# A change to a kernel

A Trainium2 kernel in raw Bass. Each change is traced through the code before it is run; then its result is given, and at the end why.

## The inputs

From the reference program:

~~~python
D_MODEL = 1024
BATCH = 1
SEQ = 512
DEPTH = 1
N_META = 16
BLOCK_Q = 128
EPS = 1e-6
NEG_INF = -1e30
SSM_WIDTH = D_MODEL // 2
SSM_GROUP = 16
SSM_GROUPS = SSM_WIDTH // SSM_GROUP
SSM_STATE = 64
DT_MIN = 1e-3
DT_MAX = 1e-1
ATT_HEADS = 4
QK_DIM = 64
V_DIM = 2 * QK_DIM
ATT_WIDTH = ATT_HEADS * V_DIM
QK_COLS = ATT_HEADS * 2 * QK_DIM
IN_COLS = SSM_WIDTH + 2 * QK_COLS + ATT_WIDTH + 2 * D_MODEL
SPLITS = (SSM_WIDTH,
          SSM_WIDTH + QK_COLS,
          SSM_WIDTH + 2 * QK_COLS,
          SSM_WIDTH + 2 * QK_COLS + ATT_WIDTH,
          SSM_WIDTH + 2 * QK_COLS + ATT_WIDTH + D_MODEL)
D_FF = ((8 * D_MODEL // 3 + 127) // 128) * 128
CONV_W = 3
DEPTH_2 = 2
CHUNK = 64
D_MIX = D_MODEL
GROUP_W = D_MIX // 4
NORM_EPS = 1e-6
MASK_VALUE = -1e30
GATE_FLOOR = 1e-20
A_KERNEL = 31
B_HEADS = 4
B_DK = GROUP_W // B_HEADS
B_DV = GROUP_W // B_HEADS
C_HEADS = 4
C_HEADDIM = GROUP_W // C_HEADS
C_GROUPS = 2
C_STATE = 128
C_CONV = 4
D_HEADS = 4
D_Q_RANK = 256
def setup_inputs(seed=0):
    out = dict(first_inputs(seed))
    for name, value in second_inputs(seed + 1).items():
        if name != "x":
            out[name + "_2"] = value
    return out
def setup_inputs(seed=0):
    import zlib
    import numpy as np
    out = dict(_drawn_inputs(seed))
    spreads = {}
    factors = {'ssm_a_re': 8.0,
     'ssm_a_im': 2.803,
     'ssm_log_dt': 2.808,
     'ssm_b_re': 3.942,
     'ssm_b_im': 3.935,
     'ssm_c_re': 3.981,
     'ssm_c_im': 3.941,
     'ssm_glu_b': 8.0,
     'q_norm_g': 4.218,
     'k_norm_g': 4.335,
     'subln_g': 3.981,
     'conv_b': 6.959,
     'post_norm_g_2': 3.042,
     'a_dw_b_2': 4.817,
     'a_ln_g_2': 8.0,
     'a_ln_b_2': 8.0,
     'a_pw_b_2': 5.95,
     'b_norm_g_2': 6.365,
     'c_norm_g_2': 3.848,
     'd_qa_g_2': 8.0,
     'd_kva_g_2': 8.0}
    for name, (base, spread) in spreads.items():
        noise = np.random.default_rng([zlib.crc32(name.encode()), seed]).standard_normal(out[name].shape)
        drawn = base * np.exp(spread * noise) if base else spread * noise
        out[name] = jnp.asarray(drawn.astype(out[name].dtype))
    for name, factor in factors.items():
        out[name] = (out[name] * factor).astype(out[name].dtype)
    return out
~~~

## The kernel

This version passes the check below. Parts that the changes do not touch are left out, as marked.

~~~python
from contextlib import ExitStack
import numpy as np
import concourse.bass as bass
from concourse import mybir
F32 = mybir.dt.float32
I32 = mybir.dt.int32
ACT = mybir.ActivationFunctionType
ALU = mybir.AluOpType
AX = mybir.AxisListType
P = 128
D = 1024
KD = D // P
# ... lines 13 to 20 left out
LAYERS = 2
NPROJ = 28
# ... lines 23 to 59 left out
NSW = 2048
# ... lines 61 to 64 left out
    order = [(0, x) for x in (0, 3, 1, 2, 4, 5, 6)] + [(1, x) for x in range(7)]
# ... lines 66 to 76 left out
READ = numbered([(i, x) for i in (0, 1) for x in (1, 2, 4, 5, 6)] + [(i, x) for i in (2, 3) for x in (1, 2, 5, 6)]
                + [(2, 4), (3, 4)] + [(i, x) for i in range(4, LAST) for x in (1, 2, 4, 5, 6) if (i, x) != EARLY] + [(LAST, x) for x in (1, 2, 5, 6, 4)])
# ... lines 79 to 83 left out
MIXED = (6, 8, 10, 12, 14, 16, 18, 20)
LATE = (22, 24, 26)
LATE_DST = {6: 8, 8: 0, 10: 2, 12: 4, 14: 10, 16: 12, 18: 14, 20: 20, 22: 26, 24: 24, 26: 22}
PAIRS = MIXED + LATE + (NPROJ, NPROJ + 2)
PRODUCTS = (0, 1, 2, 3, 5, 4, 6)
USE = {j: PRODUCTS for j in PAIRS}
# ... lines 90 to 95 left out
def place_of(j, x):
    return divmod(USE[j].index(x), 2)
def layer_loads():
    loads = []
    for j in range(NPROJ + KD):
        if j in PAIRS:
            loads += [(j, y) for y in range(4)]
        elif j - 1 not in PAIRS:
# ... lines 104 to 108 left out
NSUMS = LAYERS * (8 * len(PAIRS) + 2)
# ... lines 110 to 122 left out
    def __call__(self, name, add=1):
# ... lines 124 to 127 left out
def build(nc, a, out):
    with ExitStack() as ctx:
        def sb(name, shape, dt=F32):
            return ctx.enter_context(nc.sbuf_tensor(name, shape, dt))
        SEMS = {}
# ... lines 133 to 150 left out
        for name in ("par_in", "cst_in", "sc_far", "g_p", "ones_in", "eps_ready", "v_zero", "v_ready", "v_part", "o_turned", "v_fold", "s5_dt", "ys_gelu",
# ... lines 152 to 154 left out
                     "o_root", "o_norm", "glu_th", "ys_ready", "mix_ready", "h_ready", "ffc", "ffg", "small_in",
                     "b_tok", "a_sq", "gate_th", "c_th", "c_x", "c_acb", "c_cme", "d_root", "d_qe", "d_trig", "d_q",
                     "d_sc", "d_ex", "d_wt", "y_sq", "pos_in", "a_act", "a_dve", "a_mul", "b_act", "b_dve", "b_mul",
                     "b_zero", "c_act", "c_dve", "c_mul", "c_tok", "d_misc", "d_key", "d_mul", "d_tok", "d_tr", "g_used",
                     "par2_in", "w2_free", "x1_ready", "x2", "y_done", "dt_ready", "sq_sum", "y_sum", "sa_ready", "tb_ready", "snap", "ff_p", "ff_u", "n_read", "g_snap", "g_read", "g_c", "w_sums",
                     "late_copied", "late_added"):
            sem(name)
        ring = sb("ring", [P, WSLOTS, 1024])
        X = sb("X", [P, KD, T])
        HN = sb("HN", [P, KD, T])
        R = sb("R", [P, T])
        PJ = sb("PJ", [P, NPROJ, T])
        V = sb("V", [P, 5, 512])
        par1 = sb("params1", [P, NV1])
        cst = sb("consts", [P, NCC])
        SC = sb("SC", [P, NSC])
        def c(name, lo=0, n=None, rows=P):
            s, e = CC[name]
            return cst[0:rows, s + lo:e if n is None else s + lo + n]
# ... lines 174 to 271 left out
        SW = V[:].rearrange("p a b -> p (a b)")[:, 0:NSW]
        PAR2 = V[:].rearrange("p a b -> p (a b)")[:, NSW:NSW + LAYERS * NV2].rearrange("p (l c) -> p l c", l=LAYERS)
        def v2(l, name, k=0, m=1, rows=P):
            s_ = V2[name][0] + k
            return PAR2[0:rows, l, s_:s_ + m]
# ... lines 277 to 286 left out
        BS = SC[:, at[0]:at[0] + 2048].rearrange("p (h x q) -> p h x q", h=2, x=8)
# ... lines 288 to 341 left out
        LAYER0 = a["wst"].shape[0] - LAYERS * (NPROJ + KD)
        def ring_at(l, j, y=0):
            return (LAYER0 + NLOADS * l + LOAD_AT[j, y]) % WSLOTS
        def weight_blocks(l, j):
            w0, w1 = (a["wst"][LAYER0 + (NPROJ + KD) * l + j + x] for x in range(2))
            return w0[:, 0:512], w0[:, 512:1024], w1[:, 0:512], w1[:, 512:1024]
        def sum_block(l, j, x):
            y, z = place_of(j, x)
            return a["wsum"][l, PAIRS.index(j), y, :, 512 * z:512 * z + 512]
        def load_source(l, j, y):
            slot_ = a["wst"][LAYER0 + (NPROJ + KD) * l + j]
            if j not in PAIRS or USE[j][2 * y:2 * y + 2] == (0, 1):
                return slot_
            if y == 3:
                return weight_blocks(l, j)[3]
            return a["wsum"][l, PAIRS.index(j), y]
        def pair_block(l, j, x):
            y, z = place_of(j, x)
# ... lines 360 to 372 left out
        def _(sp):
# ... lines 374 to 378 left out
            def load(k, src=None):
                if k >= WSLOTS:
                    sp.wait_ge(*n(f"w_free{k % WSLOTS}"))
                src = w[k] if src is None else src
                sp.dma_start(ring[:, k % WSLOTS, 0:src.shape[1]], src).then_inc(SEMS[f"w_ready{k % WSLOTS}"], 16)
# ... lines 384 to 401 left out
            for l in range(LAYERS):
                for k, (j, y) in enumerate(LOADS):
                    if (j, y) == (PAIRS[0], 1):
                        sp.wait_ge(SEMS["w_sums"], 16 * (NSUMS // LAYERS) * (l + 1))
# ... lines 406 to 416 left out
            for h, q in enumerate(HE):
                for k0, k1 in EG[h]:
                    stored += 1
                    sp.wait_ge(SEMS["x2"], (LAYERS - 1) * 2 * KD + stored)
                    sp.dma_start(out[k0:k1, :, q].rearrange("a p c -> p a c"), XK[:, k0:k1, q]).then_inc(SEMS["out_done"], 16)
            sp.wait_ge(SEMS["out_done"], 16 * stored)
            sp.wait_ge(SEMS["x_again"], 16 * KD * (2 * LAYERS + 1))
        @block.tensor
        def _(pe):
# ... lines 426 to 453 left out
            for _ in range(3):
# ... lines 455 to 498 left out
            def warm(n_):
                for _ in range(n_):
# ... lines 501 to 703 left out
            pe.wait_ge(*n("o_norm"))
# ... lines 705 to 711 left out
            for i in range(2):
                for k in range(WSLOTS):
                    s = (2 + k) % 4
                    slot(s)
                    for x in range(2):
                        p = 2 * (k % 2) + x
                        put(p)
                        for h, q in enumerate(HQ):
                            for b in range(4):
                                src = PJ[:, (8 + b) if x == 0 else (4 + b), q]
                                if i == 0 and k == 0 and x == 1 and h == 0:
                                    pe.wait_ge(*n("o_turned"))
                                ins = mm(PS[p][:, h, 0:257], ring[:, s, (4 * x + b) * P:(4 * x + b) * P + P], src,
# ... lines 725 to 747 left out
            def product(i, x):
# ... lines 749 to 753 left out
                lo, hi = ([rows[:, r:r + 4, q] for q in half] for r in (0, 4))
                right = (lo[0], hi[0], TB[:, 1], TB[:, 0], hi[1], TB[:, 2], TB[:, 3])[x]
# ... lines 756 to 809 left out
            def down(g, xs):
# ... lines 811 to 821 left out
                for m in sorted({m for m, _ in steps}):
# ... lines 823 to 852 left out
            for l in range(LAYERS):
                def part(j, lo=0, hi=KD):
                    r, b = ring_at(l, j), in_bank(l, j)
                    if lo == 0:
                        slot(r)
                        take(b)
                    for i in range(lo, hi):
# ... lines 860 to 864 left out
                    if hi == KD:
# ... lines 866 to 869 left out
                def late(j, *products):
                    right = (HN[:, 0:4, HF[0]], HN[:, 4:8, HF[0]], SIDE[:, 1], SIDE[:, 0], HN[:, 4:8, HF[1]], SIDE[:, 2], SIDE[:, 3])
                    for x in products:
                        b = late_bank(l, j, x)
                        y, z = place_of(j, x)
                        if z == 0:
                            slot(ring_at(l, j, y))
                        if (j, x) == (PAIRS[0], 2):
# ... lines 878 to 892 left out
                def d_query(h):
                    x = (6, 7, 2, 3)[h]
                    take(x)
                    for b in range(2):
                        w0 = SWQ + (2 * h + b) * P
                        ins = mm(bank(x), SW[:, w0:w0 + P], CQ[:, b, :], start=(b == 0), stop=(b == 1))
                    ins.then_inc(SEMS[f"ba{x}"], 1)
                def d_keys(g):
                    for x in range(2):
                        take(4 + 2 * g + x)
                    for x in range(2):
                        b, hk = 4 + 2 * g + x, SWK + (2 * g + x) * 64
                        mm(bank(b)[64 * x:64 * x + 64], SW[:, hk:hk + 64], CK, start=True, stop=True).then_inc(SEMS[f"ba{b}"], 1)
                def d_values():
                    for x in range(2):
                        take(2 + x)
                        for t in (2 * x, 2 * x + 1):
                            ins = mm(bank(2 + x)[:, (t % 2) * 256:(t % 2) * 256 + 256], CK[:, t * P:t * P + P], SW[:, SWV:SWV + 256],
# ... lines 911 to 987 left out
                def b_out():
# ... lines 989 to 991 left out
                    for e in range(2):
                        pair = [(cc, (cc + e) % 2, slice(64 * ((cc + e) % 2), 64 * ((cc + e) % 2) + 64)) for cc in range(2)]
                        for t in range(4):
                            for cc, hh, rows in pair:
                                v0 = cc * P + 64 * hh
                                ins = mm(bank(6 + cc)[rows, t * P:t * P + P], VT[:, t, v0:v0 + 64], BS[:, hh, 4 * cc + t, :],
# ... lines 998 to 1022 left out
                def a_mix():
                    pe.wait_ge(*n("a_mul"))
                    for m in range(2):
                        take(6 + m)
                        for b in range(2):
                            o = SWP + (2 * m + b) * P
                            ins = mm(bank(6 + m), SW[:, o:o + P], CA[:, b, :], start=(b == 0), stop=(b == 1))
# ... lines 1030 to 1044 left out
                def c_turn(src, b0, who):
                    for x in range(2):
                        take(b0 + x)
                        for y in range(4):
                            t, cc = 2 * x + y // 2, y % 2
                            ins = nc.tensor.transpose(bank(b0 + x)[:, y * P:y * P + P], PJ2[:, src + cc, t * P:t * P + P], c("ident"))
# ... lines 1051 to 1091 left out
                def head(l, j, h, lo=0, hi=KD, first=False):
                    r = ring_at(l, j)
                    if lo == 0:
# ... lines 1095 to 1097 left out
                    for x in range(lo, hi):
# ... lines 1099 to 1103 left out
                    if hi == KD:
# ... lines 1105 to 1134 left out
                pe.wait_ge(*n("small_in", 16))
# ... lines 1136 to 1224 left out
                def out_pair(g, x):
                    j = NPROJ + 2 * g
                    right = (YLO[:, :, HF[0]], YHI[:, :, HF[0]], OSIDE[:, 1], OSIDE[:, 0], YHI[:, :, HF[1]], OSIDE[:, 2], OSIDE[:, 3])[x]
                    y, z = place_of(j, x)
# ... lines 1229 to 1245 left out
                HT = HF if l + 1 < LAYERS else HE
                def tail(i, h, lo=0, hi=KD):
                    r = ring_at(l, NPROJ + i)
                    q = HT[h]
                    if lo == 0:
# ... lines 1251 to 1253 left out
                    for x, src in enumerate((24, 25, 26, 27, 20, 21, 22, 23)):
                        if not lo <= x < hi:
                            continue
                        ins = mm(bank(out_bank(l, i))[:, 0:q.stop - q.start], ring[:, r, x * P:x * P + P], PJ2[:, src, q],
# ... lines 1258 to 1260 left out
                    if hi == KD:
# ... lines 1262 to 1288 left out
                if l + 1 < LAYERS:
                    pre_sum(0)
                tail(7, 1, 4, KD)
                if l + 1 < LAYERS:
# ... lines 1293 to 1303 left out
        def _(act):
# ... lines 1305 to 1314 left out
            def norm(src, ready, nb=2, width=H):
                log_exp()
                for k in range(KD):
                    ready(k)
                    af(HN[:, k, 0:nb * width], src[:, k, :], ACT.Square).then_inc(SEMS["sq_ready"], 1)
# ... lines 1320 to 1490 left out
            for _ in range(2):
# ... lines 1492 to 1545 left out
            def gelu():
                act.wait_ge(*n("ffc"))
                af(GL[:, :], CV[:, :], ACT.Gelu_apprx_tanh).then_inc(SEMS["ffg"], 1)
# ... lines 1549 to 1597 left out
            for l in range(LAYERS):
# ... lines 1599 to 1656 left out
                def b_rect(i):
                    m = 1 << i
                    act.wait_ge(SEMS["b_zero"], 1)
                    full(6)
                    full(7)
                    for b in range(P // (2 * m)):
                        r0 = 2 * m * b
                        ins = af(BS[r0:r0 + m, :, :, r0 + m:r0 + 2 * m],
# ... lines 1665 to 1843 left out
                for x in range(2):
                    rows = slice(64 * x, 64 * x + 64)
                    full(4 + x)
                    for cc in range(2):
                        src = slice(64 * ((x + cc) % 2), 64 * ((x + cc) % 2) + 64)
                        ins = af(RB[rows, cc, :], bank(4 + x)[src], ACT.Ln, bias=epsc[rows, 0:1], scale=1.0 / 64)
# ... lines 1850 to 1884 left out
                def out_square(i):
                    act.wait_ge(*n("late_added"))
                    af(PJ2[:, i, :], HNY[:, i, :], ACT.Square).then_inc(SEMS["y_sq"], 1)
                    if l + 1 == LAYERS:
                        af(HNY[:, i, :], HNY[:, i, :], ACT.Copy, scale=v2(l, "post", i))
                def evac_y(i, q):
                    b = out_bank(l, i)
                    full(b)
                    w = q.stop - q.start
                    af(PJ2[:, i, q], bank(b)[:, 0:w], ACT.Square).then_inc(SEMS["y_sq"], 1)
                    released(af(HNY[:, i, q], bank(b)[:, 0:w], ACT.Copy, scale=1.0 if l + 1 < LAYERS else v2(l, "post", i)), b)
                def half_root(b, q):
                    full(b)
                    released(af(R[:, q], bank(b)[:, 0:q.stop - q.start], ACT.Ln, bias=epsc[:, 0:1], scale=1.0 / D), b)
                    step(act.drain())
                    af(R[:, q], R[:, q], ACT.Exp, scale=-0.5).then_inc(SEMS["rms_root"], 1)
                def squares(k0, q):
                    for k in range(k0, k0 + 4):
                        act.wait_ge(*n("x2"))
                        af(HN[:, k, q], XK[:, k, q], ACT.Square).then_inc(SEMS["sq_ready"], 1)
                more = l + 1 < LAYERS
                HT = HF if more else HE
                for g, x in OUT_ORDER:
                    out_copied(g, x)
                    if (g, x) == (0, 0):
                        late_gate(26, HF[0])
                    if (g, x) == (0, 3):
                        log_exp()
                    if (g, x) in ((1, 1), (1, 2)):
                        out_square(x - 1)
                out_square(2)
                out_square(3)
                for i in range(4, KD):
                    evac_y(i, HT[0])
                half_root(2, HT[0])
                evac_y(4, HT[1])
                if more:
                    squares(0, HF[0])
                evac_y(5, HT[1])
                if more:
                    squares(4, HF[0])
                evac_y(6, HT[1])
                if more:
                    half_root(3, HF[0])
                evac_y(7, HT[1])
                half_root(2, HT[1])
                if more:
                    head(l + 1, 0, HF[0])
                    squares(0, HF[1])
                    head(l + 1, 1, HF[0])
                    squares(4, HF[1])
                    head(l + 1, 2, HF[0])
                    half_root(3, HF[1])
                    head(l + 1, 3, HF[0])
        @block.gpsimd
        def _(pool):
            n = Tally("pool", pool, SEMS)
            tt = nc.gpsimd.tensor_tensor
            def step(ins):
                ins.then_inc(SEMS["pool_step"], 1)
                pool.wait_ge(*n("pool_step"))
            nc.gpsimd.memset(SS[:, :, :, 0:1], 0.0)
            nc.gpsimd.memset(TOEP[:, :, :], 0.0).then_inc(SEMS["toep_z"], 1)
            pool.wait_ge(*n("trig"))
            pool.wait_ge(*n("dk"))
            pool.wait_ge(*n("cc"))
            nc.gpsimd.memset(DK.rearrange("p a (i n) -> p (a i) n", i=4)[:, :, 0:1], 0.0)
            def outer(dst, r, s, a):
                x = (CO, SI)[r][:, a::4, 17:28].unsqueeze(3).broadcast_to([P, 4, S5A, S5B])
                y = (CO, SI)[s][:, a::4, 5:17].unsqueeze(2).broadcast_to([P, 4, S5A, S5B])
                return tt(dst.rearrange("p (i b j) -> p i b j", i=4, b=S5A), x, y, ALU.mult)
            for a_ in range(4):
                if a_ == 3:
                    pool.wait_ge(*n("s5_ph_free"))
                pr, pi = PHASES[a_]
                outer(pr, 0, 0, a_)
                outer(PT[:, 0, :], 1, 1, a_)
                outer(pi, 0, 1, a_)
                step(outer(PT[:, 1, :], 1, 0, a_))
                tt(pr, pr, PT[:, 0, :], ALU.subtract)
                step(tt(pi, pi, PT[:, 1, :], ALU.add))
                pool.sem_inc(SEMS["s5_ph"], 1)
                if a_ == 2:
                    pool.wait_ge(*n("toep_k"))
                    for s_ in range(4):
                        rows = slice(32 * s_, 32 * s_ + 32)
                        o = TOEP[rows, :, 96 - 32 * s_:P - 32 * s_]
                        ins = tt(o, o, RAW[rows, 4, :, :], ALU.add)
# ... lines 1973 to 1983 stand in the diff
                pool.dma_start(sum_block(l, j, x), src, **how).then_inc(SEMS["w_sums"], 16)
# ... lines 1985 to 2005 stand in the diff
                    pool.wait_ge(*n("w2_free"))
                    pool.dma_start(SW[:, :], a["small"][l + 1]).then_inc(SEMS["small_in"], 16)
        @block.vector
        def _(dve):
            n = Tally("dve", dve, SEMS)
            v = nc.vector
            tt, stt, ts = v.tensor_tensor, v.scalar_tensor_tensor, v.tensor_scalar
            def link(ins):
                ins.then_inc(SEMS["dve_step"], 1)
                dve.wait_ge(*n("dve_step"))
            def mark(name):
                dve.drain().then_inc(SEMS[name], 1)
            def post(name):
                dve.sem_inc(SEMS[name], 1)
            def join():
                link(dve.drain())
            v.memset(XS.rearrange("p a r n -> p (a r n)")[:, 0:512], 1.0)
            v.memset(epsc[:, 0:1], EPS)
            v.memset(epsc[:, 1:2], 1e-5)
            v.memset(epsc[:, 2:3], 1.0)
            v.memset(junk[:, :], 0.0).then_inc(SEMS["eps_ready"], 1)
            for p in range(4):
                dve.sem_inc(SEMS[f"free{p}"], 1)
            dve.wait_ge(SEMS["par_in"], 16)
            dt, ard, th, t5, th4, th16, th48, fr, nfi, w = (s5c[:, k, :] for k in range(10))
            are, aim = (par1[:, V1[k][0]:V1[k][1]] for k in ("are", "aim"))
            LR, LI = LRI[:, 0], LRI[:, 1]
            lam0 = V1["lam"][0]
            lamv = par1[:, lam0:lam0 + 256].rearrange("p (a b c) -> p a b c", a=2, b=2)
            link(tt(T2[:, 0, 0:128].rearrange("p (a c) -> p a c", a=2), lamv[:, :, 0, :], lamv[:, :, 1, :], ALU.mult))
            v.tensor_reduce(lamc[:, 0:2], T2[:, 0, 0:128].rearrange("p (a c) -> p a c", a=2), AX.X, ALU.add)
            ts(lamc[:, 5:6], v1("qg"), 0.125, None, ALU.mult)
            ts(lamc[:, 6:7], v1("subg"), 1.0 - LAM_INIT, None, ALU.mult)
            ts(glub2[:, :], par1[:, V1["glub"][0]:V1["glub"][1]], 0.5, None, ALU.mult)
            dve.wait_ge(SEMS["ones_in"], 16)
            dve.wait_ge(SEMS["s5_dt"], 1)
            def reduced(x, k):
                link(ts(k, x, 1.0 / (2 * np.pi), MAGIC, ALU.mult, ALU.add))
                link(ts(k, k, -MAGIC, None, ALU.add))
                for part in PI2:
                    link(stt(x, k, -part, x, ALU.mult, ALU.add))
            def col16(x, m):
                return x.unsqueeze(2).broadcast_to([P, 16, m])
            def mults(lo, m):
                return c("mult", lo, m).unsqueeze(1).broadcast_to([P, 16, m])
            tt(ard, are, dt, ALU.mult)
            link(tt(th, aim, dt, ALU.mult))
            tt(MG[:, :, :], col16(ard, 5), mults(0, 5), ALU.mult)
            reduced(th, t5)
            link(ts(th4, th, 4.0, None, ALU.mult))
            reduced(th4, t5)
            def squares_half(h):
                for k in range(5, KD):
                    dve.wait_ge(SEMS["sq_ready"], KD * h + k + 1)
                    link(tt(HN[:, k, HX[h]], HN[:, k, HX[h]], HN[:, k - 1, HX[h]], ALU.add))
                post("sq_sum")
            def norm_half(h):
                for k in range(KD):
                    dve.wait_ge(SEMS[f"x_in{4 * h + k // 2}"], 16)
                dve.wait_ge(*n("rms_root"))
                for k in range(KD):
                    stt(HN[:, k, HX[h]], X[:, k, HX[h]], v1("g1", k), R[:, HX[h]], ALU.mult, ALU.mult).then_inc(SEMS["hn_ready"], 1)
            squares_half(0)
            link(ts(th16, th4, 4.0, None, ALU.mult))
            reduced(th16, t5)
            norm_half(0)
            link(ts(th48, th16, 3.0, None, ALU.mult))
            reduced(th48, t5)
            tt(SI[:, :, 0:5], col16(th, 5), mults(0, 5), ALU.mult)
            tt(SI[:, :, 5:17], col16(th4, S5B), mults(5, S5B), ALU.mult)
            link(tt(SI[:, :, 17:28], col16(th48, S5A), mults(17, S5A), ALU.mult))
            sa, ca, ka = SIN[:, 0:448], COS[:, 0:448], T2[:, 0, 0:448]
            squares_half(1)
            norm_half(1)
            reduced(sa, ka)
            link(ts(ca, sa, float(np.pi / 2), None, ALU.add))
            link(ts(ka, ca, float(np.pi), -2 * float(np.pi), ALU.is_gt, ALU.mult))
            link(tt(ca, ca, ka, ALU.add))
            ts(ca, ca, PIF, -PIF, ALU.min, ALU.max)
            link(ts(sa, sa, PIF, -PIF, ALU.min, ALU.max))
# ... lines 2086 to 2203 left out
            def gate_sums(i, late):
# ... lines 2205 to 2209 left out
                a11, a12 = ring[:, sa, 0:512], ring[:, sa, 512:1024]
                a21, a22 = ring[:, sv, 0:512], ring[:, sv, 512:1024]
                s1, s2, s3, s4 = (GS[:, i % 2, x] for x in range(4))
                if not late:
                    tt(s3, a11, a21, ALU.subtract)
                    link(tt(s1, a21, a22, ALU.add))
                else:
                    link(tt(s2, s1, a11, ALU.subtract))
                    link(tt(s4, a12, s2, ALU.subtract))
# ... lines 2219 to 2286 left out
            tt(OR[:, :, :], OR[:, :, :], o.unsqueeze(2).broadcast_to([P, 5 * HEADS, P]), ALU.mult).then_inc(SEMS["o_norm"], 1)
            dve.wait_ge(*n("o_norm"))
# ... lines 2289 to 2292 left out
            def sums(i):
# ... lines 2294 to 2297 left out
                a11, a12 = ring[:, sa, 0:512], ring[:, sa, 512:1024]
                a21, a22 = ring[:, sv, 0:512], ring[:, sv, 512:1024]
                s1, s2, s3, s4 = (SA[:, i % 2, x] for x in range(4))
                tt(s3, a11, a21, ALU.subtract)
                link(tt(s1, a21, a22, ALU.add))
                link(tt(s2, s1, a11, ALU.subtract))
                link(tt(s4, a12, s2, ALU.subtract))
# ... lines 2305 to 2308 left out
            def side_sums(lo, hi):
                link(tt(TB[:, 1], hi[1], TB[:, 0], ALU.subtract))
                post("tb_ready")
                link(tt(TB[:, 2], hi[1], lo[1], ALU.subtract))
                post("tb_ready")
                link(tt(TB[:, 3], hi[0], TB[:, 1], ALU.subtract))
# ... lines 2315 to 2342 left out
            def out_first(i):
                x0, (u2, _) = X[:, 2 * i, half[0]], kept_sums(i)
# ... lines 2345 to 2351 left out
            def out_over(i):
                x0, (u2, _) = X[:, 2 * i, half[1]], kept_sums(i)
# ... lines 2354 to 2365 left out
            def out_last(i):
                x1, (_, u3) = X[:, 2 * i + 1, half[1]], kept_sums(i)
# ... lines 2368 to 2416 left out
            def times(j):
                dve.wait_ge(*n("ffg"))
# ... lines 2419 to 2431 left out
            lo, hi = quarters(HN[:, :, :])
            link(tt(TB[:, 0], lo[1], lo[0], ALU.subtract))
            post("tb_ready")
            side_sums(lo, hi)
# ... lines 2436 to 2541 left out
            dve.wait_ge(SEMS["par2_in"], 16)
# ... lines 2543 to 2550 left out
            for l in range(LAYERS):
# ... lines 2552 to 2581 left out
                def taps(cc, lo, hi):
                    for tap in range(lo, hi):
# ... lines 2584 to 2622 left out
                def b_pick(i):
                    m = 1 << i
                    for hh in range(2):
                        got(6 + hh)
                        o = BS[:, hh].rearrange("p x (b s m) -> p x b s m", s=2, m=m)[:, :, :, 1, :]
# ... lines 2628 to 2630 left out
                def b_next(i):
# ... lines 2632 to 2634 left out
                    pairs = lambda x: x.rearrange("p a t -> p (a t)").rearrange("p (b s m) -> p b s m", s=2, m=m)
                    q, k, tot = pairs(BQ)[:, :, 1, :], pairs(BK)[:, :, 0, :], TOT[i].rearrange("p (b s) -> p b s", s=2)
# ... lines 2637 to 2869 left out
                if l == 0:
                    dve.wait_ge(SEMS["b_zero"], 1)
# ... lines 2872 to 2970 left out
                def y_sums(lo, hi, q):
                    for k in range(lo, hi):
# ... lines 2973 to 2975 left out
                def residual(h):
                    q = HF[h]
                    dve.wait_ge(*n("rms_root"))
                    for k in range(KD):
                        link(stt(PJ2[:, 8 + k, q], HNY[:, k, q], v2(l, "post", k), R[:, q], ALU.mult, ALU.mult))
                        tt(XK[:, k, q], XK[:, k, q], PJ2[:, 8 + k, q], ALU.add).then_inc(SEMS["x2"], 1)
                        if l + 1 < LAYERS and 3 <= k <= 6:
# ... lines 2983 to 2998 left out
                if l + 1 == LAYERS:
# ... lines 3000 to 3022 left out
                if l + 1 < LAYERS:
                    half_norm(HF[0])
                residual(1)
                if l + 1 < LAYERS:
# ... lines 3027 to 3030 left out
def slices(lo, n):
    return [slice(lo + P * k, lo + P * k + P) for k in range(n)]
def table(spec, values):
    out = np.zeros((P, sum(n for _, n in spec)), np.float32)
# ... lines 3035 to 3041 left out
def layout(x):
# ... lines 3043 to 3061 left out
    for l in range(LAYERS):
# ... lines 3063 to 3118 left out
    small, par2 = [], []
# ... lines 3120 to 3123 left out
    for l in range(LAYERS):
# ... lines 3125 to 3135 left out
        small.append(np.concatenate([
            np.concatenate([qb, qb[..., 64:][..., swap]], 3).transpose(1, 2, 0, 3).reshape(P, -1),
            kvb[:, :, 0].reshape(P, -1), kvb[:, :, 1].reshape(P, -1), pw.transpose(1, 2, 0, 3).reshape(P, -1)], 1))
        par2.append(par)
    z["small"] = np.stack(small)
    z["par2"] = np.stack(par2, 1)
# ... lines 3142 to 3151 left out
def kernel(**inputs):
# ... lines 3153 to 3157 left out
    aps["wsum"] = nc.dram_tensor("wsum", (LAYERS, len(PAIRS), 3, P, 1024), F32, kind="Internal").ap()
# ... lines 3159 to 3162 left out
~~~

## The check

Each version is built for the chip and then run in the instruction-level simulator with its race detector on. The run must end, and the outputs must be finite and agree with the reference within bounds. A version can fail by a data race, a semaphore race, a deadlock, NaN or inf, wrong values, a read of memory that it has not written, or a refusal by the build. The simulator fills memory that was never written with NaN and refuses most reads of bytes that still belong to an earlier tile.

## Change 1, to the kernel above

~~~diff
--- before.py
+++ after.py
@@ -1973,11 +1973,6 @@
                     step(ins)
                     pool.sem_inc(SEMS["toep"], 1)
                     nc.gpsimd.memset(V[:, 0, :], 0.0).then_inc(SEMS["v_zero"], 1)
-            pool.wait_ge(SEMS["o_norm"], 1)
-            pool.dma_start(PAR2[:, :, :], a["par2"]).then_inc(SEMS["par2_in"], 16)
-            pool.dma_start(SW[:, :], a["small"][0]).then_inc(SEMS["small_in"], 16)
-            nc.gpsimd.memset(BS[:, :, :, :], 0.0).then_inc(SEMS["b_zero"], 1)
-            pool.wait_ge(SEMS["ffg"], 1)
             pairs = [(l, j) for l in range(LAYERS) for j in PAIRS]
             sums = [0]
             def sum_step(l, j, x, src, **how):
@@ -1985,21 +1980,32 @@
                 sums[0] += 1
             def sums_landed():
                 pool.wait_ge(SEMS["w_sums"], 16 * sums[0])
-            for l, j in pairs:
-                a11, a12, a21, a22 = weight_blocks(l, j)
-                for x, src in ((3, a21), (2, a11), (5, a21), (4, a12)):
-                    sum_step(l, j, x, src)
-                sums_landed()
-                sum_step(l, j, 3, a22, accum_op=ALU.add)
-                sum_step(l, j, 5, a11, accum_op=ALU.add)
-                sums_landed()
-                sum_step(l, j, 2, sum_block(l, j, 3), accum_op=ALU.add)
-                sums_landed()
-                sum_step(l, j, 4, sum_block(l, j, 2), accum_op=ALU.add)
-                if place_of(j, 1) != (0, 1):
-                    sum_step(l, j, 0, a11)
-                    sum_step(l, j, 1, a12)
-                sums_landed()
+            def weight_sums(lo, hi):
+                for p in range(lo, hi, 2):
+                    two_pairs = [(l, j, weight_blocks(l, j)) for l, j in pairs[p:p + 2]]
+                    for l, j, (a11, a12, a21, a22) in two_pairs:
+                        for x, src in ((3, a21), (2, a11), (5, a21), (4, a12)):
+                            sum_step(l, j, x, src)
+                    sums_landed()
+                    for l, j, (a11, a12, a21, a22) in two_pairs:
+                        sum_step(l, j, 3, a22, accum_op=ALU.add)
+                        sum_step(l, j, 5, a11, accum_op=ALU.add)
+                    sums_landed()
+                    for l, j, _ in two_pairs:
+                        sum_step(l, j, 2, sum_block(l, j, 3), accum_op=ALU.add)
+                    sums_landed()
+                    for l, j, (a11, a12, a21, a22) in two_pairs:
+                        sum_step(l, j, 4, sum_block(l, j, 2), accum_op=ALU.add)
+                        if place_of(j, 1) != (0, 1):
+                            sum_step(l, j, 0, a11)
+                            sum_step(l, j, 1, a12)
+                    sums_landed()
+            weight_sums(0, 12)
+            pool.wait_ge(SEMS["o_norm"], 1)
+            pool.dma_start(PAR2[:, :, :], a["par2"]).then_inc(SEMS["par2_in"], 16)
+            pool.dma_start(SW[:, :], a["small"][0]).then_inc(SEMS["small_in"], 16)
+            nc.gpsimd.memset(BS[:, :, :, :], 0.0).then_inc(SEMS["b_zero"], 1)
+            weight_sums(12, len(pairs))
             assert sums[0] == NSUMS
             for l in range(LAYERS):
                 if l + 1 < LAYERS:
~~~

### Trace

1. The diff by hunk.
 - Hunk 1 removes from the Pool stream the `o_norm` wait, the `PAR2` and `SW` DMAs, the `BS` memset and the `ffg` wait.
 - Hunk 2 replaces the loop over one pair by `weight_sums(lo, hi)`, which takes `pairs[p:p + 2]` and runs four stages over both. It touches DRAM `wsum`, DRAM `wst` and `w_sums`.
 - Hunk 2 then calls `weight_sums(0, 12)`, puts the removed SBUF work back without the `ffg` wait, and calls `weight_sums(12, len(pairs))`.

2. Shapes of the loop. `PAIRS` has 8 (`MIXED`) + 3 (`LATE`) + 2 = 13 entries, so `pairs` has 26: indices 0 to 12 are layer 0, 13 to 25 are layer 1. The first call takes p = 0, 2, ..., 10; the second takes 12, 14, ..., 24. Every pair is visited once. p = 12 takes `pairs[12]` = (0, 30) and `pairs[13]` = (1, 6), from two different layers.

3. Number of DMAs. A pair gives 4 + 2 + 1 + 1 = 8, plus 2 where `place_of(j, 1) != (0, 1)`. `NSUMS = LAYERS * (8 * len(PAIRS) + 2)` = 2 * 106 = 212, so one pair per layer has the extra two. The assertion on 212 stays true, because regrouping changes no number.

4. Are the stages ordered within one pair? Block 3 is first a copy of a21, then += a22; block 2 is a11, then += block 3; block 4 is a12, then += block 2. Block 5 is a21, then += a11. Between any two that depend on each other stands `sums_landed()`, which waits for 16 times all issued DMAs. The Trainium skill's DMA page says accumulates and reads of earlier writes need the earlier completion semaphore, and that only the full increment means landed. The full total is awaited, so the in-flight DMAs that share `w_sums` do not fool this wait. In one stage the two pairs write different `[l, index]` planes. This closes.

5. Is it safe to start the first 12 before `o_norm`? `weight_blocks` reads `a["wst"]`, an input; `sum_block` writes `a["wsum"]`, an internal DRAM tensor. Neither is in SBUF, so `ring`, `V` and `BS` are not touched. Their sources and destinations need no `o_norm` or `ffg`.

6. The moved SBUF work. `PAR2` and `SW` both alias `V`, and `BS` aliases `SC`; all three remain behind `pool.wait_ge(SEMS["o_norm"], 1)`. The old `ffg` wait stood after those three, so it guarded only the sums, which step 5 shows touch no SBUF. Is there a cycle? `weight_sums(0, 12)` waits only on its own DMAs, so from there Pool reaches the `o_norm` wait without help from another engine. `par2_in`, `small_in` and `b_zero` may come later but do come.

7. Who waits on `w_sums` elsewhere? In the SP stream: `if (j, y) == (PAIRS[0], 1): sp.wait_ge(SEMS["w_sums"], 16 * (NSUMS // LAYERS) * (l + 1))`. For l = 0 the value is 16 * 106 = 1696; for l = 1 it is 3392. The first value meant that the first 106 DMAs, exactly those of layer 0, had landed. Does it still mean that?

8. Old order by hand. Pairs 0 to 12 are issued one after another, 106 DMAs, then `sums_landed()` at 1696, and only then is pair 13 issued. At 1696 all of layer 0 is complete.

9. New order by hand. Which pair has the extra two? The output order is left out; `out_pair` has `j = NPROJ + 2 * g`. A guess is j = 28, index 11, as the pair whose second block is not product 1. `USE = {j: PRODUCTS for j in PAIRS}` is printed, but the line that changes it for one pair is left out. Under that reading, after p = 10 the total is 12 * 8 + 2 = 98, or 1568.

10. p = 12, stage one: four copies for (0, 30) and four for (1, 6), total 106, or 1696. The SP wait for layer 0 is met here. At that point for (0, 30): block 3 holds only a21, block 5 only a21, block 2 only a11 and block 4 only a12. Still to come are += a22, += a11, += block 3 and += block 2, counted in 107 to 114, beyond what SP waits for.

11. If the extra pair were instead index 12, the total before p = 12 would be 96, stage one would end at 104, and 106 would fall inside stage two. SP would still be released before the accumulates into blocks 2 and 4. If it were any of 0 to 10, the numbers of step 9 hold. So the wait is short of its meaning in every case.

12. Does SP read those blocks on the strength of this wait alone? `load_source(0, 30, 1)` and `(0, 30, 2)` return `a["wsum"][0, 12, 1]` and `[0, 12, 2]`, which hold products 2, 3, 5 and 4. The next printed `w_sums` wait is at (PAIRS[0], 1) of layer 1, after every load of layer 0. In between SP waits for `w_free*`, posted by consumers of ring slots.

13. Could another chain order Pool's last accumulates before those loads? Signals that Pool gives consumers in layer 0 are `par2_in`, `small_in` and `b_zero`, all issued before `weight_sums(12, ...)`. The `small[1]` load comes after all sums, but serves layer 1. Pool's `w2_free` wait is a wait by Pool and orders nothing for SP. No printed line gives the missing edge. The loads run on an SP queue and the accumulates on the Pool queue; the Trainium skill's DMA page says nothing orders DMAs across engines except the completion semaphore.

14. By time the loads for j = 30 come late in layer 0, after many products, so the accumulates have probably landed and the values would probably be right. The order is luck nevertheless, and a detector that looks for an ordering sees a read of `wsum[0, 12]` beside its writes.

15. Layer 1: 3392 = 16 * 212 is reached only when every DMA has landed, so that wait remains sound.

16. Weighing. Stage order, moved SBUF accesses, counts and liveness close. What remains is the layer-0 threshold, met halfway through a batch that mixes (0, 30) with (1, 6), which leaves SP's loads of `wsum[0, 12]` unordered with Pool's accumulating DMAs. A semaphore finding is the lesser possibility, and wrong values are unlikely on timing. The forecast is a data race in DRAM.

Verdict before the run: it fails with a data race (chance of passing: 10 in 100).

### Result

The version failed with a data race.

~~~text
RaceCondition: Single-core race (core 0)
READ(wsum) without proper synchronization with prior op WRITE(wsum) that updates w_sums to 1712, but this READ only waited on w_sums >= 1696. Both are SDMA packets (numbered per (queue, engine) ring, over the whole run, in the order their producers registered them): prior is packets on SWDGE queue 0 (qPoolDynamic) engines 0,1,2,3,4,5,6,7,8,9,10,11,12,13,14,15 (#108 on engine 0); current is packets on HWDGE queue of SP (qSPDynamicHW) engines 0,1,2,3,4,5,6,7,8,9,10,11,12,13,14,15 (#200 on engine 0): different DMA queues, and nothing but a waited semaphore orders packets across queues. Remedy: wa [cut]
Prior Instruction I-8208 :  PL DMACopy wait:S[w_sums]>=1696 out=[dt.float32@wsum_set+4850176:[[1024, 128], [1, 512]]] in=[dt.float32@wst_set+19268096:[[1024, 128], [1, 512]]] queue=qPoolDynamic mode=Copy oob_is_err=True cce_op=AluOpType.add single_packet=False ant_dge_precooked=False  update:S[w_sums]+=16
Current Instruction I-423 :  SP DMACopy wait:S[w_free3]>=43 out=[dt.float32@ring_set+3072:[[4096, 128], [1, 1024]]] in=[dt.float32@wsum_set+4849664:[[1024, 128], [1, 1024]]] queue=qSPDynamicHW mode=Copy oob_is_err=True cce_op=AluOpType.bypass single_packet=False ant_dge_precooked=True  update:S[w_ready3]+=16
~~~

## Trying a fix

Step 10 found this fault. The message's 1712 is the 107th DMA, I-8208, adding a22 into block 3 of (0, 30); the 1696 in its own wait is also the SP threshold for I-423. A repair must land all 106 layer-0 DMAs before issuing layer 1.

~~~diff
--- before.py
+++ after.py
@@ -1983,5 +1983,5 @@
             def weight_sums(lo, hi):
                 for p in range(lo, hi, 2):
-                    two_pairs = [(l, j, weight_blocks(l, j)) for l, j in pairs[p:p + 2]]
+                    two_pairs = [(l, j, weight_blocks(l, j)) for l, j in pairs[p:min(p + 2, hi)]]
                     for l, j, (a11, a12, a21, a22) in two_pairs:
                         for x, src in ((3, a21), (2, a11), (5, a21), (4, a12)):
@@ -2006,5 +2006,6 @@
             pool.dma_start(SW[:, :], a["small"][0]).then_inc(SEMS["small_in"], 16)
             nc.gpsimd.memset(BS[:, :, :, :], 0.0).then_inc(SEMS["b_zero"], 1)
-            weight_sums(12, len(pairs))
+            weight_sums(12, len(PAIRS))
+            weight_sums(len(PAIRS), len(pairs))
             assert sums[0] == NSUMS
             for l in range(LAYERS):
~~~

The slice now stops at `hi`, so index 12 runs alone and its last `sums_landed()` awaits 1696 before layer 1 starts. Layer 1 visits 13 to 25 in six batches of two and one of one, so the total stays 212. Later increments follow Pool's wait at 1696, so they cannot satisfy it early. The remaining risk is an ordering that the removed `ffg` wait supplied to left-out lines. Chance of passing: 90 in 100.

The patched version passed the check.

The passing run confirms the layer split; it was not run on a chip. The patch cures the fault, giving up the joint batch of (0, 30) and (1, 6). The six pairings of layer 0 and the early start stay, while the batches of layer 1 now begin at index 13, so its pairings shift by one and index 25 runs alone. "A repair must land all 106 layer-0 DMAs before issuing layer 1" is too strong: a separate semaphore per layer, with the waits of Pool and SP adapted, would also do if the kernel can spare one.

## Why change 1 failed

The deciding rule, as the message puts it, is that nothing but a waited semaphore orders packets across queues; the Trainium skill's DMA page likewise says to wait on the first DMA's completion semaphore before issuing the dependent one. Before the change each pair finished before the next was issued, so SP's layer-0 count could be reached only by layer-0 DMAs. A chip has no ordering here either and could load partial sums; whether its timing would expose this is not run.

The trace in hindsight. The forecast of a data race was right. Steps 10 and 12 decided it and hold: the layer-0 count is reached before the accumulates of (0, 30), and SP's loads rely on that count. Those accumulates are DMAs 107, 108, 111 and 113, inside the range of step 10.

Step 9 guessed the place of the pair with two extra DMAs, since the line that changes `USE` for one pair is left out. The message rules out index 12, where Pool's wait before stage two would be 104 * 16 = 1664. It does not tell index 11 from 0 to 10, and step 11 shows that the numbers are the same for all of them. Step 12 took the layout from the printed `PRODUCTS` and `USE` lines, assuming that the unseen line leaves j = 30 alone; the offsets confirm plane (0, 12, 1) and the place of product 3 there, while plane (0, 12, 2) is not in the message.

Step 13's doubt about a hidden ordering is settled by the reported race. Step 14's estimate of timing is not run. The patched version passed with the moved SBUF work and without the `ffg` wait, which bears out the verdict of steps 5 and 6, and no second fault showed. Where step 6 says that the old `ffg` wait guarded only the sums, it leaves out the `small[1]` load into `SW`, which also stood after that wait; the load keeps its own `w2_free` wait.

To carry over. When DMAs counted on one semaphore are batched or reordered, list which DMAs lie below each waiter's threshold and check that they still include the last write of everything that waiter reads on the strength of that wait. Check also that no later DMA can fill the count while one of them is in flight, especially in a batch that crosses a layer boundary.
